# A change to a kernel

A Trainium2 kernel in Tile for eight cores. Each change is traced through the code before it is run; then its result is given, and at the end why.

## The inputs

From the reference program:

~~~python
D_MODEL = 2048
BATCH = 1
SEQ = 512
DEPTH = 1
HEAD_DIM = 128
ROPE_THETA = 10000.0
BLOCK = 128
A_PATTERNS = ((128, 1), (512, 4), (2048, 16))
A_HEADS_PER_GROUP = 4
A_GROUPS = len(A_PATTERNS)
A_HEADS = A_HEADS_PER_GROUP * A_GROUPS
A_QKV = A_HEADS * HEAD_DIM
A_OUT = A_HEADS_PER_GROUP * HEAD_DIM
B_Q_HEADS = 8
B_KV_HEADS = 2
B_GROUP = B_Q_HEADS // B_KV_HEADS
B_WINDOW = 128
B_Q = B_Q_HEADS * HEAD_DIM
B_KV = B_KV_HEADS * HEAD_DIM
IN_COLS = 3 * A_QKV + B_Q + 2 * B_KV + 2 * D_MODEL
PEER_HEADS = 8
PEER_QDIM = 256
PEER_HALF = PEER_QDIM // 2
N_KEYS = 128
N_EXPERTS = N_KEYS * N_KEYS
PEER_TOPK = 16
PEER_CHUNK = 128
PLE_DIM = 256
LN_EPS = 1e-5
DN_ALPHA = (2 * DEPTH) ** 0.25
DN_BETA = (8 * DEPTH) ** -0.25
kernel_name = "hybrid_dilated_swa_peer_deepnorm"
_drawn_inputs = setup_float32
def setup_float32(seed: int = 0) -> dict:
    key = jax.random.key(0)
    ks = jax.random.split(key, 18)
    f = jnp.float32
    def nrm(k, shape, scale):
        return jax.random.normal(k, shape, f) * scale
    return {
        "x": nrm(ks[0], (BATCH, SEQ, D_MODEL), 1.0),
        "p": nrm(ks[1], (DEPTH, BATCH, SEQ, PLE_DIM), 1.0),
        "w_in": nrm(ks[2], (DEPTH, D_MODEL, IN_COLS), D_MODEL ** -0.5),
        "sinks": nrm(ks[3], (DEPTH, B_Q_HEADS), 0.5),
        "w_branch_a": nrm(ks[4], (DEPTH, A_OUT, D_MODEL), A_OUT ** -0.5),
        "w_branch_b": nrm(ks[5], (DEPTH, B_Q, D_MODEL), B_Q ** -0.5),
        "w_out": nrm(ks[6], (DEPTH, D_MODEL, D_MODEL), DN_BETA * D_MODEL ** -0.5),
        "ln1_g": 1.0 + nrm(ks[7], (DEPTH, D_MODEL), 0.02),
        "ln1_b": nrm(ks[8], (DEPTH, D_MODEL), 0.02),
        "peer_wq": nrm(ks[9], (DEPTH, D_MODEL, PEER_HEADS * PEER_QDIM), D_MODEL ** -0.5),
        "peer_subkeys": nrm(ks[10], (DEPTH, PEER_HEADS, 2, N_KEYS, PEER_HALF), PEER_HALF ** -0.5),
        "peer_u": nrm(ks[11], (DEPTH, N_EXPERTS, D_MODEL), D_MODEL ** -0.5),
        "peer_v": nrm(ks[12], (DEPTH, N_EXPERTS, D_MODEL), DN_BETA * PEER_HEADS ** -0.5),
        "ple_gate": nrm(ks[13], (DEPTH, D_MODEL, D_MODEL), D_MODEL ** -0.5),
        "ple_proj": nrm(ks[14], (DEPTH, PLE_DIM, D_MODEL), DN_BETA * PLE_DIM ** -0.5),
        "ln2_g": 1.0 + nrm(ks[15], (DEPTH, D_MODEL), 0.02),
        "ln2_b": nrm(ks[16], (DEPTH, D_MODEL), 0.02),
    }
def setup_float32(seed=0):
    import zlib
    import numpy as np
    out = dict(_drawn_inputs(seed))
    spreads = {}
    factors = {'sinks': 8.0, 'ln2_g': 2.748, 'ln2_b': 2.901}
    for name, (base, spread) in spreads.items():
        noise = np.random.default_rng([zlib.crc32(name.encode()), seed]).standard_normal(out[name].shape)
        drawn = base * np.exp(spread * noise) if base else spread * noise
        out[name] = __import__('jax').numpy.asarray(drawn.astype(out[name].dtype))
    for name, factor in factors.items():
        out[name] = (out[name] * factor).astype(out[name].dtype)
    return out
def setup_inputs():
    return {k: jnp.asarray(v).astype(jnp.bfloat16) for k, v in setup_float32(0).items()}
~~~

## The kernel

This version passes the check below. Parts that the changes do not touch are left out, as marked.

~~~python
import numpy as np
import concourse.bass as bass
import concourse.tile as tile
from concourse import mybir
from concourse.kernels.custom_comms import mesh
BF = mybir.dt.bfloat16
F32 = mybir.dt.float32
U32 = mybir.dt.uint32
ALU = mybir.AluOpType
ACTF = mybir.ActivationFunctionType
AX = mybir.AxisListType
RG = [list(range(8))]
ALPHA = float(2.0 ** 0.25)
SCALE = float(128.0 ** -0.5)
# ... lines 15 to 29 left out
def _tables():
# ... lines 31 to 51 left out
    ident = np.eye(128, dtype=np.float32)
# ... lines 53 to 59 left out
def kernel(tc, ins, outs):
# ... lines 61 to 74 left out
    kvh = pid // 4
    x_d = ins["x"][0]
    w_d = ins["w_in"][0]
    with ExitStack() as es:
        cst = es.enter_context(tc.tile_pool(name="cst", bufs=1))
        blk = es.enter_context(tc.tile_pool(name="blk", bufs=22))
        b8 = es.enter_context(tc.tile_pool(name="b8", bufs=6))
        wk = es.enter_context(tc.tile_pool(name="wk", bufs=2))
        dr = es.enter_context(tc.tile_pool(name="dr", bufs=1, space=bass.MemoryType.DRAM))
        ps = es.enter_context(tc.tile_pool(name="ps", bufs=2, space=bass.MemoryType.PSUM))
        flip = [0]
        def evac(out, in_, scale=None, act=False):
            flip[0] += 1
            if act or flip[0] % 2:
                if scale is None:
                    nc.scalar.copy(out, in_)
                else:
                    nc.scalar.mul(out, in_, scale)
            else:
                if scale is None:
                    nc.vector.tensor_copy(out, in_)
                else:
                    nc.vector.tensor_scalar(out, in_, scale, None, ALU.mult)
        def mm():
            return ps.tile([128, 512], F32, name="mm", tag="mm", bufs=4)
        def aux():
            return ps.tile([128, 512], F32, name="aux", tag="aux", bufs=2)
        def auxt():
            return ps.tile([128, 8, 128], BF, name="auxt", tag="aux", bufs=2)
        def utr():
            return ps.tile([128, 8, 128], BF, name="utr", tag="utr", bufs=2)
# ... lines 106 to 109 left out
        def sm2(shape, dt, name):
            return wk.tile(shape, dt, name=name, tag="t2", bufs=6)
# ... lines 112 to 119 left out
        with tc.manual_schedule(engines={mybir.EngineType.PE}):
            clock = [0.0]
            later = []
            def after(delay, cost, fn):
                later.append((clock[0] + delay, len(later), cost, fn))
            def due(limit):
                while True:
                    ready = [e for e in later if e is not None and e[0] <= limit]
                    if not ready:
                        return
                    e = min(ready, key=lambda z: (z[0], z[1]))
                    later[e[1]] = None
                    clock[0] = max(clock[0], e[0]) + e[2]
                    e[3]()
            def pe(cost, fn, arrive=0.0):
                due(max(clock[0], arrive))
# ... lines 136 to 141 stand in the diff
            def fill():
                while any(e is not None for e in later):
                    nxt = min(e[0] for e in later if e is not None)
                    if nxt <= clock[0] or not fillers:
                        due(max(nxt, clock[0]))
                    else:
                        cost, fn = fillers.pop(0)
                        fn()
                        clock[0] += cost
            def pairs(ap):
                return ap.bitcast(F32)
            cc = cst.tile([128, 512], BF, name="cc")
            nc.scalar.dma_start(out=cc[:], in_=c_d[:, :])
            ident, swap, ones, iota = (cc[:, i * 128:(i + 1) * 128] for i in range(4))
            xr, wqd = [], []
            v = w_d[:, bass.ds(pid * 512, 512)].rearrange("(k p) c -> p k c", p=128)
            def load_quad(h):
                t = b4([128, 4, 512], BF, "wqd")
                nc.sync.dma_start(out=t[:], in_=v[:, h * 4:(h + 1) * 4, :])
                wqd.append(t)
            for tb in range(4):
                t = b4([128, 2048], BF, "xr")
                nc.sync.dma_start(out=t[:], in_=x_d[tb * 128:(tb + 1) * 128, :])
                xr.append(t)
# ... lines 166 to 169 left out
            def load_mat(col):
                t = b4([128, 16, 128], BF, "wm")
                nc.sync.dma_start(out=t[:], in_=w_d[:, bass.ds(col, 128)].rearrange("(k p) c -> p k c", p=128))
                return t
            def load_rows(dram, src=None):
                res = []
                v = dram.rearrange("(a c i s) n -> a i c s n", a=4, c=8, s=2)
                for h in range(2):
                    t = b4([128, 8, 256], BF, "wrows")
                    if src is not None:
                        hold(t[0:1, 0, 0:1], src)
                    for a in range(4):
                        nc.sync.dma_start(out=t[a * 32:(a + 1) * 32].rearrange("p (c s) n -> p c s n", s=2), in_=v[a][:, h * 4:(h + 1) * 4])
                    res.append(t)
                return lambda k, c: res[k // 8][:, k % 8, c * 128:(c + 1) * 128]
            def load_pair(dram, src=None):
                res = []
                v = dram.rearrange("(k p) c -> p k c", p=128)
                for h in range(2):
                    t = b4([128, 8, 256], BF, "wpair")
                    if src is not None:
                        hold(t[0:1, 0, 0:1], src)
                    nc.sync.dma_start(out=t[:], in_=v[:, h * 8:(h + 1) * 8, :])
                    res.append(t)
                return lambda k, c: res[k // 8][:, k % 8, c * 128:(c + 1) * 128]
            w_sn = load_mat(4096 + pid * 128 + kvh * 1024)
            load_quad(3)
            rp = b4([128, 2, 1024], BF, "rp")
            nc.sync.dma_start(out=rp[:, :, 0:512], in_=rope_d[:, :, :].rearrange("a p t -> p a t"))
            nc.sync.dma_start(out=rp[:, :, 512:768], in_=rope_d[:, :, bass.ds(par * 256, 256)].rearrange("a p t -> p a t"))
            nc.sync.dma_start(out=rp[:, :, 768:1024], in_=rope_d[:, :, bass.ds(256 - par * 256, 256)].rearrange("a p t -> p a t"))
            w_qB = load_mat(4608 + pid * 128)
            mb = cst.tile([128, 256], BF, name="mb")
            nc.sync.dma_start(out=mb[:], in_=mb_d[:, :])
            snk_b = cst.tile([128, 1], BF, name="snk_b")
# ... lines 205 to 211 stand in the diff
                nc.sync.dma_start(out=xo[a * 32:(a + 1) * 32], in_=xv[bass.ds(pid % 4, 1), bass.ds(kvh, 1), a].rearrange("q e j b f -> (q e j) b f"))
            gw = [load_pair(w_d[:, bass.ds(6144 + n * 2048 + pid * 256, 256)]) for n in range(2)]
            xT = [t8([128, 8, 512], BF, "xT") for _ in range(2)]
            def x_block(tb):
                for h in range(2):
                    t = utr() if h else auxt()
                    for k in range(8):
                        nc.tensor.transpose(t[:, k, :], xr[tb][:, (h * 8 + k) * 128:(h * 8 + k + 1) * 128], ident)
                    ov = xT[h][:].rearrange("p k (a m) -> p k a m", a=2)[:, :, :, tb * 64:(tb + 1) * 64]
                    evac(ov, t[:].rearrange("p k (m a) -> p k a m", a=2))
            def xall(k):
                return xT[k // 8][:, k % 8, :]
            uts, urs, wqs, after_norm = [], [], [], []
            hT = [None, None]
# ... lines 226 to 231 stand in the diff
                    if src is not None:
                        hold(ur[0:1, 0, 0:1], src)
                    v = ins["peer_u"][0][ec * 128:(ec + 1) * 128, :].rearrange("(b j) (a f) -> a j b f", b=4, a=4)
                    for a in range(4):
                        nc.sync.dma_start(out=ur[a * 32:(a + 1) * 32], in_=v[a])
                    urs.append(ur)
            def u_load():
                ec = len(uts)
# ... lines 240 to 245 stand in the diff
                for c in range(0, 8, 2):
                    nc.vector.transpose(dst[:, c:c + 2], src[:, c:c + 2])
                u_fetch()
            wo = []
            lnt = b4([128, 512], BF, "lnt")
            nc.gpsimd.memset(lnt[:], 0.0)
            for n, nm in enumerate(("ln1_g", "ln1_b")):
                for a in range(4):
                    nc.sync.dma_start(out=lnt[a * 32 + n:a * 32 + n + 1, :], in_=ins[nm][0:1, a * 512:(a + 1) * 512])
            lng = cst.tile([8, 2, 256], BF, name="lng")
            for n, nm in enumerate(("ln2_g", "ln2_b")):
                nc.sync.dma_start(out=lng[:, n, :], in_=ins[nm][0].rearrange("(d f) -> d f", d=8))
            eps = cst.tile([128, 1], F32, name="eps")
            nc.gpsimd.memset(eps[:], 1e-5)
            sel = cst.tile([8, 128], BF, name="sel")
            nc.sync.dma_start(out=sel[:], in_=sel_d[:, :])
            tok = cst.tile([128, 128], F32, name="tok")
            nc.sync.dma_start(out=tok[:], in_=tok_d[:, :])
            wba = b4([128, 4, 256], BF, "wba")
            nc.sync.dma_start(out=wba[:], in_=ins["w_branch_a"][0].rearrange("(k p) c -> p k c", p=128))
            wbb = b4([128, 8, 256], BF, "wbb")
            nc.sync.dma_start(out=wbb[:], in_=ins["w_branch_b"][0].rearrange("(k p) c -> p k c", p=128))
            for k in range(2):
                t = b4([128, 2048], BF, "wo")
                nc.sync.dma_start(out=t[:], in_=ins["w_out"][0][k * 128:(k + 1) * 128, :])
                wo.append(t)
            wop = []
            def permute_wo():
                for k in range(2):
                    t = b4([128, 16, 128], BF, "wop")
                    for e in range(2):
                        nc.gpsimd.tensor_scalar(t[:].rearrange("p (c s) (a i) -> p s c a i", s=2, a=4)[:, e],
                                                wo[k][:].rearrange("p (a c i s) -> p s c a i", a=4, c=8, s=2)[:, e], 0.5, None, ALU.mult)
                    wop.append(t)
            wbr = [wba, wbb]
            zs = t8([128, 8, 512], BF, "zs")
            zr = t8([128, 8, 512], BF, "zr")
# ... lines 283 to 287 left out
            def quad_first(tb):
                for j in range(4):
                    if tb == 0:
                        quads[j] = mm()
                    for k in range(4):
                        nc.tensor.matmul(quad_cols(quads[j][:], tb), wqd[0][:, k, j * 128:(j + 1) * 128], quad_cols(xall(k), tb), start=tb == 0 and k == 0, stop=False)
            def quad(j, part):
                q = quads[j]
                for k in range(part * 4, part * 4 + 4):
                    nc.tensor.matmul(q[:], wqd[k // 4][:, k % 4, j * 128:(j + 1) * 128], xall(k), start=False, stop=k == 15)
                if part < 3:
                    return
                nc.scalar.copy(zs[:, 2 * j, :], q[:])
                nc.vector.tensor_copy(zs[:, 2 * j + 1, 0:256], q[:, 256:512])
                nc.vector.tensor_copy(zs[:, 2 * j + 1, 256:512], q[:, 0:256])
            def single(w, dst, q):
                def part(p):
                    for k in range(p * 4, p * 4 + 4):
                        nc.tensor.matmul(q[:], w[:, k, :], xall(k), start=k == 0, stop=k == 15)
                    if p == 3:
                        nc.scalar.copy(dst, q[:])
                for p in range(4):
                    pe(1.05, lambda: part(p))
            zq = cst.tile([128, 512], BF, name="zq")
# ... lines 312 to 316 left out
            def quad_parts(part):
                for j in range(4):
                    pe(1.05, lambda: quad(j, part))
            quad_parts(1)
            quad_parts(2)
            def blocks(ap):
# ... lines 323 to 350 stand in the diff
            vB = cst.tile([128, 4, 128], BF, name="vB")
            qAt = cst.tile([128, 768], BF, name="qAt")
            kA0 = cst.tile([128, 512], BF, name="kA0")
            kA12 = cst.tile([128, 512], BF, name="kA12")
            vA0 = cst.tile([128, 4, 128], BF, name="vA0")
# ... lines 356 to 390 stand in the diff
                n = len(pieces)
# ... lines 392 to 397 stand in the diff
                    for m in range(c0, m1):
                        nc.tensor.matmul(s[:, (m - c0) * 128:(m - c0 + 1) * 128], pieces[m][0], pieces[m][1], start=True, stop=True)
                    last = m1 == n
# ... lines 401 to 434 stand in the diff
            orB = t8([128, 8, 512], BF, "orB")
            ob_v = osB[:].rearrange("p (a m) -> p a m", a=2)
            left = [4, 2]
            def done_b():
# ... lines 439 to 448 stand in the diff
                attend("b", pcs, mb[:, (0 if b else 128):256], snk[:, 0:1], ob_v[:, :, b * 64:(b + 1) * 64],
                       done_b)
            def attend_a(u):
                sl = slice(u * 128, (u + 1) * 128)
                pcs = [(qAt[:, sl], nat(kA0, kb), vA0[:, kb, :]) for kb in ((1, 2, 3) if u else (0, 1))]
                for g in (1, 2):
                    for kb in range(u + 1):
                        qo, ko = g * 256, (g - 1) * 256
# ... lines 457 to 481 stand in the diff
            sg = b4([128, 4, 2, 256], BF, "sg")
            def gate(h, n, c):
                st = [0]
                q = []
# ... lines 486 to 508 stand in the diff
            nc.sync.dma_start(out=pr[:], in_=ins["p"][0][0].rearrange("(b t) c -> t b c", t=128))
            skT = cst.tile([128, 2, 128], BF, name="skT")
            pT = cst.tile([128, 2, 512], BF, name="pT")
            xm = cst.tile([128, 16, 64], BF, name="xm")
# ... lines 513 to 518 stand in the diff
                lnf = wk.tile([128, 8, 32, 2], BF, name="lnf", tag="mg")
                nc.vector.transpose(pairs(lnf[:].rearrange("p c j s -> p (c j s)")).rearrange("p (c j) -> p c j", c=8),
                                    pairs(lnt[:]).rearrange("p (c i) -> p c i", c=8))
                nc.vector.tensor_copy(lnp[:].rearrange("p n (c s) -> p n c s", s=2), lnf[:, :, 0:2, :].rearrange("p c n s -> p n c s"))
                t = utr()
                for c in range(2):
                    nc.tensor.transpose(t[:, c, :], sk[:, c, :], ident)
                nc.scalar.copy(skT[:], t[:, 0:2, :])
            def p_table():
                t = utr()
                for tb in range(4):
                    for h in range(2):
                        nc.tensor.transpose(t[:, h * 4 + tb, :], pr[:, tb, h * 128:(h + 1) * 128], ident)
                for c in range(2):
# ... lines 533 to 540 stand in the diff
                warm = wk.tile([128, 1], F32, name="warm", tag="warm")
                nc.scalar.activation(warm[:], y[:, 0, 0:1], ACTF.Sqrt, scale=0.0)
                nc.scalar.activation(cat[:, :, 1, :], y, ACTF.Square)
                def stats():
                    st = aux()
                    for c in range(16):
                        nc.tensor.matmul(st[:, 0:2 * n], ones, cat[:, c, :, :], start=c == 0, stop=c == 15)
                    mu, e2 = st[:, 0:n], st[:, n:2 * n]
                    mv = wk.tile([128, 3, n], F32, name="mv", tag="mv")
                    nc.vector.tensor_copy(mv[:, 2, :], mu)
                    nc.vector.tensor_tensor(mv[:, 0, :], mv[:, 2, :], mv[:, 2, :], ALU.mult)
                    nc.vector.scalar_tensor_tensor(mv[:, 1, :], e2, 1e-5, mv[:, 0, :], ALU.add, ALU.subtract)
                    nc.scalar.activation(mv[:, 1, :], mv[:, 1, :], ACTF.Sqrt)
                    shp = [128, 16, n]
                    nc.vector.tensor_tensor(y, y, mv[:, 2:3, :].to_broadcast(shp), ALU.subtract)
                    nc.vector.tensor_tensor(y, y, lnp[:, gi, :].unsqueeze(2).to_broadcast(shp), ALU.mult)
                    nc.vector.reciprocal(mv[:, 1, :], mv[:, 1, :])
                    nc.vector.tensor_tensor(y, y, mv[:, 1:2, :].to_broadcast(shp), ALU.mult)
                    nc.vector.tensor_tensor(dst, y, lnp[:, gi + 1, :].unsqueeze(2).to_broadcast(shp), ALU.add)
                    after(1.5 + 0.08 * n, 0.0, cont)
                    if then is not None:
                        after(0.2, 0.3, then)
                after(1.25, 0.55, stats)
            h1f = cst.tile([128, 16, 64], F32, name="h1f")
            oA = orA[:].rearrange("p (j a) (r t) -> p j (a r) t", j=4, r=4)
            def branch(h, c, mg):
                hs = slice(h * 32, (h + 1) * 32)
                y = mm()
                for i in range(8):
                    nc.tensor.matmul(y[:, 256:512], wbr[1][:, i, c * 128:(c + 1) * 128],
                                     orB[:, i, :].rearrange("p (r t) -> p r t", r=8)[:, :, hs], start=i == 0, stop=i == 7)
# ... lines 572 to 580 stand in the diff
                    c = c2 * 2 + ci
                    for k in range(2):
                        nc.tensor.matmul(q[:, ci * 256:(ci + 1) * 256], wop[k][:, c, :], mg[:, k, :], start=k == 0, stop=k == 1)
                evac(ms[:, :, c2 * 2:c2 * 2 + 2, :], q[:].rearrange("p (c s t) -> p s c t", c=2, s=8), act=True)
            def mixed(h, mr):
                hs = slice(h * 32, (h + 1) * 32)
                q = aux()
                for r in range(8):
                    nc.tensor.matmul(q[:], ident, mr[:, r, :], start=r == 0, stop=r == 7)
                y = h1f[:, :, hs]
                nc.vector.scalar_tensor_tensor(y, xm[:, :, hs], ALPHA, q[:].rearrange("p (c t) -> p c t", c=16), ALU.mult, ALU.add)
                h1s = wk.tile([128, 16, 32], BF, name="h1s", tag="h1s", bufs=1)
                def cont():
                    hT[h] = t8([128, 8, 512], BF, "hT")
                    ag(hT[h][:], h1s[:].rearrange("p c t -> p (c t)"))
                    after(5.2, 4.2, lambda: queries(h))
                    if h == 0:
                        after_norm.append(h1s[0:1, 0, 0:1])
                        for _ in range(2):
                            u_load()
                        u_fetch()
# ... lines 602 to 604 left out
            tv = cst.tile([128, 4, 2, 16], F32, name="tv")
            ti = cst.tile([128, 4, 2, 16], U32, name="ti")
            bv = cst.tile([128, 4, 16], F32, name="bv")
            bi = cst.tile([128, 4, 16], U32, name="bi")
            gs = cst.tile([128, 4, 2], F32, name="gs")
            pk = cst.tile([128, 4, 3, 16], BF, name="pk")
            ksend = cst.tile([16, 3, 512], BF, name="ksend")
            iota16 = iota8[:, 0:16, 0]
            gr = [None, None]
            def top16(vals, idx, src, scratch):
# ... lines 615 to 621 left out
            def queries(h):
# ... lines 623 to 629 left out
                if h == 0:
                    waiting.append(lambda: scores(h, qT))
# ... lines 632 to 722 left out
            def embed_add(h, pls):
                plr = sm2([128, 8, 64], BF, "plr")
                a2a(plr[:], pls[h][:].rearrange("p s c t -> p s (c t)"))
                nc.gpsimd.tensor_scalar(hbp[:, :, h * 32:(h + 1) * 32], plr[:].rearrange("p s (c t) -> p (s c) t", c=2), 0.5, None, ALU.mult)
            on_gate = [[], []]
            gls = []
            def weigh(h, ec, gl):
                gv = gl[:, h * 256:(h + 1) * 256].rearrange("p (b r t) -> p b r t", b=2, r=8)
                nc.vector.tensor_tensor(gv, gv, gr[h][:, :, ec, :].rearrange("p r (b t) -> p b r t", b=2), ALU.mult)
            def expert(ec, h):
                q = mm()
                for k in range(16):
                    nc.tensor.matmul(q[:, 0:256], uts[ec][:, k // 2, :, k % 2], hk(h, k).rearrange("p r (b t) -> p b r t", b=2), start=k == 0, stop=k == 15)
                if ec // 4 == len(gls):
                    gls.append(b4([128, 4, 512], BF, "gl"))
                gl = gls[ec // 4][:, ec % 4, :]
                nc.scalar.activation(gl[:, h * 256:(h + 1) * 256], q[:, 0:256], ACTF.Gelu)
                if gr[h] is None:
                    on_gate[h].append(lambda: weigh(h, ec, gl))
                else:
                    weigh(h, ec, gl)
            fill()
            for h in range(2):
                mg = wk.tile([128, 2, 256], BF, name="mg", tag="mg")
                ms = t8([128, 8, 16, 32], BF, "ms")
                mr = t8([128, 8, 512], BF, "mr")
                while fillers and h == 1:
                    cost, fn = fillers.pop(0)
                    pe(cost, fn)
                for c in range(2):
                    pe(1.6, lambda c=c: branch(h, c, mg))
                if h == 0 and fillers:
                    cost, fn = fillers.pop(0)
                    pe(cost, fn)
# ... lines 757 to 762 stand in the diff
            hbp = wk.tile([128, 16, 64], BF, name="hbp", tag="ra")
            pls = [wk.tile([128, 8, 2, 32], BF, name="pls", tag="m1") for _ in range(2)]
            vt = []
            def v_fetch():
                ec = len(vt)
                if ec < 16:
                    t = b4([128, 2048], BF, "vt")
                    nc.sync.dma_start(out=t[:], in_=ins["peer_v"][0][ec * 128:(ec + 1) * 128, :])
                    vt.append(t)
            def row_tables():
                q = aux()
# ... lines 774 to 776 left out
                for e in range(2):
                    nc.gpsimd.tensor_scalar(stk[:, e, e * 16:(e + 1) * 16], tok[:, 0:16], 2048.0, None, ALU.mult)
                hb = wk.tile([128, 16, 64], BF, name="hb", tag="ra")
                nc.gpsimd.tensor_tensor(h1f[:], h1f[:], lnp[:, 1, :].unsqueeze(2).to_broadcast([128, 16, 64]), ALU.add)
                nc.gpsimd.tensor_scalar(hb[:], h1f[:], ALPHA, None, ALU.mult)
                hrow = b8.tile([64, 2048], BF, name="hrow", tag="b8")
                def second():
                    for h in range(2):
                        t = utr()
                        for c in range(8):
                            nc.tensor.transpose(t[0:64, c, :], hbp[:, h * 8 + c, :], ident)
                        evac(act=True, out=hrow[:, h * 1024:(h + 1) * 1024], in_=t[0:64, :, :].rearrange("p c d -> p (c d)"))
                    hv = hrow[:].rearrange("t (a c i s) -> t s c a i", a=4, c=8, s=2)
                    for h in range(2):
                        t = utr()
                        for c in range(8):
                            nc.tensor.transpose(t[0:64, c, :], hb[:, h * 8 + c, :], ident)
                        for e in range(2):
                            ov = hv[:, e, h * 4:(h + 1) * 4]
                            nc.vector.tensor_tensor(ov, ov, t[0:64].rearrange("t (c s) (a i) -> t s c a i", s=2, a=4)[:, e], ALU.add)
# ... lines 797 to 801 left out
                after(2.0, 2.2, second)
# ... lines 803 to 805 left out
            def next_due():
                ts = [e[0] for e in later if e is not None]
# ... lines 808 to 811 left out
            while n[1] < 16:
                while len(uts) < min(16, n[0] + 4):
                    u_load()
                if len(uts) == 16:
                    room = 22 - (16 - n[1]) - 4 - (2 if pg is not None and n[1] < 12 else 0)
                    while len(vt) < min(room, 16):
                        v_fetch()
                if n[1] == 4 and pg is None:
                    pg = load_rows(ins["ple_gate"][0])
# ... lines 821 to 826 stand in the diff
                    if n[1] in (10, 11):
                        pe(4.8, lambda c=n[1] - 10: embed(c, pls))
                        if n[1] == 11:
                            for h in range(2):
                                embed_add(h, pls)
                    if n[1] == 14:
                        pe(0.3, row_tables)
                else:
                    due(max(next_due(), clock[0]))
# ... lines 836 to 839 left out
            def v_part(b, c4, snd):
                q = mm()
                for ec in range(16):
                    if ec == 8:
                        due(clock[0] + 2.1)
                    nc.tensor.matmul(q[:], gls[ec // 4][:, ec % 4, b * 128:(b + 1) * 128], vt[ec][:, c4 * 512:(c4 + 1) * 512], start=ec == 0, stop=ec == 15)
                evac(snd[:, c4 * 512:(c4 + 1) * 512], q[:], act=True)
            def v_block(d):
                q = mm()
                for ec in range(16):
                    nc.tensor.matmul(q[:, 0:256], gls[ec // 4][:, ec % 4, 384:512], vt[ec][:, d * 256:(d + 1) * 256], start=ec == 0, stop=ec == 15)
                sd = wk.tile([128, 256], BF, name="sd", tag="m1")
                nc.scalar.copy(sd[:, 0:112], q[:, 0:112])
                nc.vector.tensor_copy(sd[:, 112:256], q[:, 112:256])
                rd = wk.tile([128, 256], BF, name="rd", tag="mg")
# ... lines 855 to 914 left out
~~~

## The check

Each version is built for the chip and then run in the instruction-level simulator with its race detector on. The run must end, and the outputs must be finite and agree with the reference within bounds. A version can fail by a data race, a semaphore race, a deadlock, NaN or inf, wrong values, a read of memory that it has not written, or a refusal by the build. The simulator fills memory that was never written with NaN and refuses most reads of bytes that still belong to an earlier tile. Tile gives a tile its slot at its first write; tiles of one tag take their slots in the order in which the code first writes them, while other ready work may be reordered; a deadlock over slots is found when the kernel is built. The race detector takes semaphore waits and drains, with what follows from them, as order. Queue order serves between TensorE's matmuls and transposes, except in the row-tile case below; on another engine it does not order a compute instruction's write after an earlier compute instruction's read, whatever the distance. It also counts as data races, when nothing orders them, two engines on one PSUM bank and 32-partition quadrant, reads included; two matmuls from different row tiles of one tiling mode into one bank and quadrant; and two Pool instructions in which different Q7 cores both read or both write the same 16 partitions, the cores being counted from each operand's start partition. A wait on an engine's compute instruction covers its earlier compute instructions. Most reads of SBUF or PSUM bytes last written under another tensor's name are refused, padding included.

## Change 1, to the kernel above

~~~diff
--- before.py
+++ after.py
@@ -136,6 +136,12 @@
                 clock[0] = max(clock[0], arrive)
                 fn()
                 clock[0] += cost
+            def after_at(t, cost, fn):
+                after(t - clock[0], cost, fn)
+            lanes = {"v": 0.0, "a": 0.0}
+            def lane(k, ready, dur):
+                lanes[k] = max(lanes[k], ready) + dur
+                return lanes[k]
             fillers = []
             def hold(dst, src):
                 nc.vector.tensor_copy(dst, src)
@@ -205,7 +211,7 @@
             nc.sync.dma_start(out=snk_b[:], in_=ins["sinks"][0:1, :].to_broadcast([128, 1]))
             ma = b4([128, 1408], BF, "ma")
             nc.sync.dma_start(out=ma[:], in_=ma_d[bass.ds(par, 1), :, :].rearrange("a p t -> p (a t)"))
-            snk = cst.tile([128, 2], F32, name="snk")
+            snk = cst.tile([128, 1], F32, name="snk")
             xo = b4([128, 2, 512], BF, "xo")
             xv = x_d.rearrange("(q b j e) (a f) -> q e a j b f", q=4, b=2, e=2, a=4)
             for a in range(4):
@@ -226,6 +232,8 @@
             def u_fetch(src=None):
                 if len(urs) < 16 and (len(urs) < 4 or after_norm):
                     ec = len(urs)
+                    if src is None and ec < 4:
+                        src = orA[0:1, 0, 0:1]
                     if src is None and 4 <= ec < 8:
                         src = after_norm[0]
                     ur = b4([128, 4, 512], BF, "ur")
@@ -240,6 +248,8 @@
                 if ec == len(urs):
                     u_fetch()
                 ut = b4([128, 8, 128, 2], BF, "ut")
+                if ec < 4:
+                    nc.vector.tensor_copy(ut[0:1, 0:8:2, 0, 0], osA[0:1, 128:132])
                 uts.append(ut)
                 dst = pairs(ut[:].rearrange("p c e s -> p (c e s)")).rearrange("p (c b j) -> p c b j", c=8, b=4)
                 src = pairs(urs[ec][:].rearrange("p b f -> p (b f)")).rearrange("p (b c i) -> p c b i", b=4, c=8)
@@ -323,28 +333,33 @@
                 return ap.rearrange("p (b a m) -> p a b m", b=4, a=2)
             def halves(ap):
                 return ap.rearrange("p (a b m) -> p a b m", a=2, b=4)
-            def roped(src, tab, dst, in_blocks):
+            have = {}
+            def roped(name, src, tab, dst, in_blocks, t0):
                 n, w = src.shape[1], src.shape[2]
-                a = wk.tile([128, 2, 768], BF, name="ra", tag="ra")
+                a = wk.tile([128, 2, 768], BF, name="ra", tag="ra") if name in ("kB", "kA12") else wk.tile([128, 2, 768], BF, name="rw", tag="w4", bufs=3)
+                t0 = lane("v", t0 + 0.3, 0.2 + n * w * 0.001)
                 for e in range(2):
                     nc.vector.tensor_tensor(a[:, e, 0:n * w].rearrange("p (n w) -> p n w", n=n), src,
                                             tab[:, e:e + 1, :].to_broadcast([128, n, w]), ALU.mult)
                 def second():
                     for c0 in range(0, n * w, 512):
                         m = min(512, n * w - c0)
-                        r = aux()
+                        r = mm() if c0 else aux()
                         nc.tensor.matmul(r[:, 0:m], ident, a[:, 0, c0:c0 + m], start=True, stop=False)
                         nc.tensor.matmul(r[:, 0:m], swap, a[:, 1, c0:c0 + m], start=False, stop=True)
                         if in_blocks:
                             nc.scalar.copy(blocks(dst), halves(r[:]))
                         else:
                             nc.scalar.copy(dst[:, c0:c0 + m], r[:, 0:m])
-                after(1.3, n * w * 0.001, second)
+                    have[name] = lane("a", clock[0] + 0.26, 0.05 + n * w * 0.0009)
+                    join(name)
+                after_at(t0 + 0.15, n * w * 0.00105, second)
             def tokens_major(src, n, o):
                 t = utr()
                 for b in range(n):
-                    nc.tensor.transpose(t[:, b, :], src[:, b * 128:(b + 1) * 128], ident)
+                    nc.tensor.transpose(t[:, b, :], src(b), ident)
                 nc.scalar.copy(o[:], t[:, 0:n, :])
+                lane("a", clock[0] + 0.26, 0.1 * n + 0.06)
             tab_t, tab_o, tab_ox = rp[:, :, 0:512], rp[:, :, 512:768], rp[:, :, 512:1024]
             qB = cst.tile([128, 512], BF, name="qB")
             kB = cst.tile([128, 512], BF, name="kB")
@@ -356,35 +371,29 @@
             vA1 = cst.tile([128, 2, 128], BF, name="vA1")
             vA2 = cst.tile([128, 2, 128], BF, name="vA2")
             zf = zrn[:].rearrange("p r t -> p (r t)")
-            def consume_a():
-                roped(zr[:, 3:4, :], tab_ox, kA0[:], True)
-                roped(zr[:, 0:3, 0:256], tab_o, qAt[:], False)
-                roped(zr[:, 4:6, 0:256], tab_o, kA12[:], False)
-                u_fetch(zr[0:1, 0, 0:1])
-                wqs.append(load_rows(ins["peer_wq"][0], zr[0:1, 0, 0:1]))
-                u_fetch(zr[0:1, 0, 0:1])
-                v_ = sm2([128, 512], BF, "v_")
-                nc.vector.tensor_copy(blocks(v_[:]), halves(zr[:, 6, :]))
-                after(1.5, 0.3, lambda: tokens_major(v_[:], 4, vA0))
-                after(0.5, 0.15, lambda: tokens_major(zr[:, 7, 0:256], 2, vA1))
+            def consume_a(t0):
+                roped("kA0", zr[:, 3:4, :], tab_ox, kA0[:], True, t0)
+                roped("qA", zr[:, 0:3, 0:256], tab_o, qAt[:], False, t0)
+                roped("kA12", zr[:, 4:6, 0:256], tab_o, kA12[:], False, t0)
+                va = sm2([128, 512], BF, "va")
+                nc.vector.tensor_copy(blocks(va[:]), halves(zr[:, 6, :]))
+                lane("v", t0, 0.2)
+                after_at(t0 + 3.5, 0.15, lambda: tokens_major(lambda b: zr[:, 7, b * 128:(b + 1) * 128], 2, vA1))
+                after_at(t0 + 3.0, 0.3, lambda: tokens_major(lambda b: va[:, b * 128:(b + 1) * 128], 4, vA0))
                 permute_wo()
-                join("a")
-            def consume_b():
+            def consume_b(t0):
                 kz = sm2([128, 512], BF, "kz")
                 nc.vector.tensor_copy(kz[:], zf[:, bass.ds(2048 + kvh * 512, 512)])
-                roped(kz[:].unsqueeze(1), tab_t, kB[:], True)
-                v_ = sm2([128, 512], BF, "v_")
+                roped("kB", kz[:].unsqueeze(1), tab_t, kB[:], True, lane("v", t0 + 0.4, 0.2))
                 vz = sm2([128, 512], BF, "vz")
-                nc.vector.tensor_copy(vz[:], zf[:, bass.ds(3072 + kvh * 512, 512)])
-                nc.vector.tensor_copy(blocks(v_[:]), halves(vz[:]))
-                after(2.5, 0.3, lambda: tokens_major(v_[:], 4, vB))
+                nc.vector.tensor_copy(blocks(vz[:]), halves(zf[:, bass.ds(3072 + kvh * 512, 512)]))
+                after_at(t0 + 5.5, 0.3, lambda: tokens_major(lambda b: vz[:, b * 128:(b + 1) * 128], 4, vB))
                 v2 = sm2([128, 256], BF, "v2")
                 nc.vector.tensor_copy(v2[:], zf[:, bass.ds(pid * 256, 256)])
-                after(2.5, 0.15, lambda: tokens_major(v2[:], 2, vA2))
-                join("b")
-            def consume_q():
-                roped(zq[:].unsqueeze(1), tab_t, qB[:], True)
-                join("q")
+                after_at(t0 + 5.6, 0.15, lambda: tokens_major(lambda b: v2[:, b * 128:(b + 1) * 128], 2, vA2))
+                lane("v", t0, 0.4)
+            def consume_q(t0):
+                roped("qB", zq[:].unsqueeze(1), tab_t, qB[:], True, t0)
             def nat(t, b):
                 return t[:, b * 128:(b + 1) * 128]
             def attend(kind, pieces, mask, init, dst, done=None):
@@ -392,6 +401,10 @@
                 w = n * 128
                 sm = wk.tile([128, 896], F32, name="sm", tag="w4", bufs=3)
                 mx = wk.tile([128, 5], F32, name="mx", tag="mx", bufs=6)
+                sink = 1 if kind == "b" else 0
+                if sink:
+                    nc.vector.tensor_copy(sm[:, w:w + 1], snk[:, 0:1])
+                t = clock[0] + 0.26
                 for c0 in range(0, n, 4):
                     s = mm()
                     m1 = min(n, c0 + 4)
@@ -401,34 +414,38 @@
                     sl = slice(c0 * 128, m1 * 128)
                     nc.vector.tensor_tensor_reduce(sm[:, sl], s[:, 0:(m1 - c0) * 128], mask[:, sl], 1.0, init if c0 == 0 else mx[:, 4:5],
                                                    ALU.add, ALU.max, mx[:, 0:1] if last else mx[:, 4:5])
+                    t = lane("v", t, 0.15 + (m1 - c0) * 0.118)
                 nc.vector.tensor_scalar(mx[:, 1:2], mx[:, 0:1], -SCALE, None, ALU.mult)
+                t = lane("v", t, 0.07)
                 pb = sm2([128, 896], BF, "pb")
-                nc.scalar.activation(pb[:, 0:w], sm[:, 0:w], ACTF.Exp, bias=mx[:, 1:2], scale=SCALE, accum_out=mx[:, 2:3])
-                if kind == "b":
-                    nc.scalar.activation(mx[:, 3:4], snk[:, 1:2], ACTF.Exp, bias=mx[:, 1:2])
-                    nc.vector.tensor_tensor(mx[:, 2:3], mx[:, 2:3], mx[:, 3:4], ALU.add)
-                nc.vector.reciprocal(mx[:, 2:3], mx[:, 2:3])
+                nc.scalar.activation(pb[:, 0:w + sink], sm[:, 0:w + sink], ACTF.Exp, bias=mx[:, 1:2], scale=SCALE, accum_out=mx[:, 2:3])
+                t = lane("a", t + 0.12, 0.27 + 0.109 * n)
                 def second():
-                    t = utr()
-                    for m in range(n):
-                        nc.tensor.transpose(t[:, m, :], pb[:, m * 128:(m + 1) * 128], ident)
+                    nc.vector.reciprocal(mx[:, 2:3], mx[:, 2:3])
+                    dg = wk.tile([128, 128], BF, name="dg", tag="ob", bufs=3)
+                    nc.vector.tensor_scalar(dg[:], ident, mx[:, 2:3], None, ALU.mult)
                     pt = sm2([128, 7, 128], BF, "pt")
-                    evac(pt[:, 0:n, :], t[:, 0:n, :])
+                    for c0 in range(0, n, 4):
+                        m1 = min(n, c0 + 4)
+                        tq = ps.tile([128, 4, 128], F32, name="tq", tag="utr", bufs=2)
+                        for m in range(c0, m1):
+                            nc.tensor.matmul(tq[:, m - c0, :], pb[:, m * 128:(m + 1) * 128], dg[:], start=True, stop=True)
+                        if m1 == 4:
+                            nc.scalar.copy(pt[:, c0:m1, :], tq[:, 0:m1 - c0, :])
+                            r = lane("a", clock[0] + 0.26, 0.48)
+                        else:
+                            nc.vector.tensor_copy(pt[:, c0:m1, :], tq[:, 0:m1 - c0, :])
+                            r = lane("v", clock[0] + 0.26, 0.1 + (m1 - c0) * 0.12)
                     def third():
                         o = aux()
                         for m in range(n):
-                            nc.tensor.matmul(o[:, 0:128], pt[:, m, :], pieces[m][2], start=m == 0, stop=m == n - 1)
-                        ob = wk.tile([128, 128], BF, name="ob", tag="ob", bufs=3)
-                        nc.vector.tensor_scalar(ob[:], o[:, 0:128], mx[:, 2:3], None, ALU.mult)
-                        def fourth():
-                            t2 = auxt()
-                            nc.tensor.transpose(t2[:, 0, :], ob[:], ident)
-                            nc.scalar.copy(dst, t2[:, 0, :] if kind == "a" else t2[:, 0, :].rearrange("p (a m) -> p a m", a=2))
-                            if done is not None:
-                                done()
-                        after(0.6 + n * 0.07, 0.07, fourth)
-                    after(0.6 + n * 0.18, n * 0.07, third)
-                after(1.2 + n * 0.35, n * 0.07, second)
+                            nc.tensor.matmul(o[:, 0:128], pieces[m][2], pt[:, m, :], start=m == 0, stop=m == n - 1)
+                        nc.scalar.copy(dst, o[:, 0:128] if kind == "a" else o[:, 0:128].rearrange("p (a m) -> p a m", a=2))
+                        lane("a", clock[0] + 0.26, 0.2)
+                        if done is not None:
+                            done()
+                    after_at(r + 0.15, n * 0.07, third)
+                after_at(t + 0.5, n * 0.07, second)
             osA = cst.tile([128, 256], BF, name="osA")
             osB = cst.tile([128, 512], BF, name="osB")
             orA = b4([128, 8, 256], BF, "orA")
@@ -439,10 +456,14 @@
                 left[0] -= 1
                 if left[0] == 0:
                     ag(orB[:], osB[:])
+                    after(4.4, 0.0, lambda: None)
             def done_a():
                 left[1] -= 1
                 if left[1] == 0:
                     ag(orA[:], osA[:])
+                    u_fetch(orA[0:1, 0, 0:1])
+                    wqs.append(load_rows(ins["peer_wq"][0], orA[0:1, 0, 0:1]))
+                    u_fetch(orA[0:1, 0, 0:1])
                     after(3.0, 0.0, lambda: None)
             def attend_b(b):
                 pcs = [(nat(qB, b), nat(kB, kb), vB[:, kb, :]) for kb in ((b - 1, b) if b else (0,))]
@@ -457,25 +478,29 @@
                         pcs.append((qAt[:, qo + u * 128:qo + (u + 1) * 128], kA12[:, ko + kb * 128:ko + (kb + 1) * 128], (vA1 if g == 1 else vA2)[:, kb, :]))
                 attend("a", pcs, ma[:, 512:1408] if u else ma[:, 0:512], -3e38, osA[:, sl],
                        done_a)
-            joined = []
-            def join(kind):
-                joined.append(kind)
-                if "a" in joined and "b" in joined and len(joined) == 2 or kind != "q" and len(joined) == 3:
-                    after(2.6, 0.4, lambda: attend_a(1))
-                    after(3.4, 0.4, lambda: attend_a(0))
-                if len(joined) == 3:
-                    for b in range(4):
-                        after(4.0 + 1.2 * b, 0.3, lambda b=b: attend_b(b))
+            started = set()
+            def join(name):
+                a, b = {"kA0", "qA", "kA12"}, {"kB", "qB"}
+                if "a" not in started and a <= set(have):
+                    started.add("a")
+                    t = max(have[k] for k in a) + 0.15
+                    after_at(t, 0.5, lambda: attend_a(1))
+                    after_at(t + 0.01, 0.28, lambda: attend_a(0))
+                if "b" not in started and b <= set(have):
+                    started.add("b")
+                    t = max(max(have[k] for k in b) + 0.15, clock[0] + 0.9)
+                    for n in range(4):
+                        after_at(t + 0.5 * n, 0.07 if n == 0 else 0.14, lambda n=n: attend_b(n))
             single(w_sn, zsn[:], aux())
             ag(zrn[:], zsn[:])
-            after(4.6, 0.0, consume_b)
+            after(4.9, 0.0, lambda t=clock[0] + 4.5: consume_b(t))
             quad_parts(3)
             a2a(zr[:], zs[:])
-            after(4.4, 0.0, consume_a)
+            after(4.9, 0.0, lambda t=clock[0] + 4.9: consume_a(t))
             single(w_qB, zq[:], mm())
-            after(0.8, 0.0, consume_q)
+            due(clock[0] - 0.5)
+            consume_q(clock[0] + 0.7)
             nc.vector.tensor_scalar(snk[:, 0:1], snk_b[:], 1.0 / SCALE, None, ALU.mult)
-            nc.vector.tensor_copy(snk[:, 1:2], snk_b[:])
             iot = cst.tile([128, 128, 8], BF, name="iot")
             nc.vector.tensor_copy(iot[:], iota.unsqueeze(2).to_broadcast([128, 128, 8]))
             iota8 = iot[:]
@@ -486,23 +511,25 @@
                 def part():
                     if st[0] == 0:
                         q.append(mm())
-                    for k in range(st[0], st[0] + 8):
+                    for k in range(st[0], st[0] + 4):
                         nc.tensor.matmul(q[0][:, 0:256], gw[n](k, c), xall(k).rearrange("p (r t) -> p r t", r=8)[:, :, h * 32:(h + 1) * 32], start=k == 0, stop=k == 15)
-                    st[0] += 8
+                    st[0] += 4
                     if st[0] == 16:
                         if h == 1 and n == 1:
                             u_load()
                         nc.scalar.activation(sg[:, n * 2 + c, h, :], q[0][:, 0:256], ACTF.Tanh, scale=0.5)
+                        if h == 1:
+                            nc.gpsimd.tensor_scalar(sg[:, n * 2 + c, h, :], sg[:, n * 2 + c, h, :], 1.0, None, ALU.add)
                 return part
             for h in range(2):
                 for n in range(2):
                     for c in range(2):
                         part = gate(h, n, c)
-                        for _ in range(2):
+                        for _ in range(4):
                             if h == 0:
-                                pe(1.05, part)
+                                pe(0.53, part)
                             else:
-                                fillers.append((1.05, part))
+                                fillers.append((0.53, part))
             sk = wk.tile([128, 2, 128], BF, name="sk", tag="m1")
             nc.sync.dma_start(out=sk[:], in_=ins["peer_subkeys"][0][0].rearrange("c n d -> n c d"))
             pr = wk.tile([128, 4, 256], BF, name="pr", tag="w4", bufs=3)
@@ -513,6 +540,7 @@
             lnp = cst.tile([128, 2, 16], F32, name="lnp")
             def tables():
                 xf = wk.tile([128, 8, 64, 2], BF, name="xf", tag="ra")
+                hold(xf[0:1, 0, 0, 0:1], osA[0:1, 128:129])
                 nc.vector.transpose(pairs(xf[:].rearrange("p c t s -> p (c t s)")).rearrange("p (c b j) -> p c b j", c=8, b=2),
                                     pairs(xo[:].rearrange("p b f -> p (b f)")).rearrange("p (b c i) -> p c b i", b=2, c=8))
                 nc.scalar.copy(xm[:].rearrange("p (c s) t -> p c s t", s=2), xf[:].rearrange("p c t s -> p c s t"))
@@ -533,8 +561,6 @@
                     for a in range(2):
                         nc.vector.tensor_copy(pT[:, c, :].rearrange("p (h a r t) -> p a r h t", h=2, a=2, r=4)[:, a],
                                               t[:, c * 4:(c + 1) * 4, :].rearrange("p r (h t a) -> p a r h t", h=2, a=2)[:, a])
-            fillers.append((0.15, tables))
-            fillers.append((0.6, p_table))
             def layer_norm(y, n, gi, dst, cont, then=None):
                 cat = wk.tile([128, 16, 2, n], BF, name="cat", tag="cat", bufs=1)
                 nc.vector.tensor_copy(cat[:, :, 0, :], y)
@@ -572,9 +598,15 @@
                 for j in range(4):
                     nc.tensor.matmul(y[:, 0:256], wbr[0][:, j, c * 128:(c + 1) * 128], oA[:, j, :, hs], start=j == 0, stop=j == 3)
                 m1 = wk.tile([128, 2, 256], BF, name="m1", tag="m1")
-                for a in range(2):
-                    nc.vector.scalar_tensor_tensor(m1[:, a, :], sg[:, a * 2 + c, h, :], 1.0, y[:, a * 256:(a + 1) * 256], ALU.add, ALU.mult)
-                nc.vector.tensor_tensor(mg[:, c, :], m1[:, 0, :], m1[:, 1, :], ALU.add)
+                if h == 0:
+                    for a in range(2):
+                        nc.vector.scalar_tensor_tensor(m1[:, a, :], sg[:, a * 2 + c, h, :], 1.0, y[:, a * 256:(a + 1) * 256], ALU.add, ALU.mult)
+                    nc.vector.tensor_tensor(mg[:, c, :], m1[:, 0, :], m1[:, 1, :], ALU.add)
+                else:
+                    ye = wk.tile([128, 2, 256], F32, name="ye", tag="ra")
+                    nc.scalar.copy(ye[:].rearrange("p a t -> p (a t)"), y[:])
+                    nc.gpsimd.tensor_tensor(m1[:], sg[:, c::2, h, :], ye[:], ALU.mult)
+                    nc.gpsimd.tensor_tensor(mg[:, c, :], m1[:, 0, :], m1[:, 1, :], ALU.add)
             def w_out_part(c2, mg, ms):
                 q = mm()
                 for ci in range(2):
@@ -757,6 +789,8 @@
                 for c2 in range(8):
                     pe(0.55, lambda c2=c2: w_out_part(c2, mg, ms))
                 a2a(mr[:], ms[:].rearrange("p s c t -> p s (c t)"))
+                if h == 0:
+                    pe(0.15, tables)
                 after(4.3 if h == 0 else 8.0, 2.1, lambda h=h, mr=mr: mixed(h, mr))
             pj = cst.tile([128, 2, 256], BF, name="pj")
             nc.sync.dma_start(out=pj[:], in_=ins["ple_proj"][0].rearrange("(k p) c -> p k c", p=128))
@@ -821,6 +855,8 @@
                 if seen[0] and n[0] < 16 and (n[0] <= n[1] or (not seen[1] and n[0] < 8)):
                     pe(2.1, lambda: expert(n[0], 0))
                     n[0] += 1
+                    if n[0] == 4:
+                        pe(0.6, p_table)
                 elif seen[1]:
                     pe(2.1, lambda: expert(n[1], 1))
                     n[1] += 1
~~~

### Trace

1. Hunks, in order.
 - `after_at`, `lane`: pure Python timing.
 - `snk` shrinks to one column.
 - `u_fetch` takes `orA` as source for ec < 4.
 - `u_load` adds a 4-element write into `ut` from `osA`.
 - `roped`: tag `ra` or `w4`, `mm()` for the second chunk, and `join(name)`.
 - `tokens_major` takes a function.
 - `consume_a/b/q` get times; fetches and `peer_wq` move to `done_a`; `va`, `vz`, `v2` use tag `t2`.
 - `attend`: sink as a column of `sm`, `dg` (tag `ob`), `tq` (tag `utr`), product turned round, `fourth` removed.
 - `join` rewritten.
 - Gates go in four parts; `sg` for h=1 gets +1 on gpsimd.
 - `tables` and `p_table` leave the fillers; `branch` for h=1 uses `ye` (tag `ra`) and gpsimd.

2. PE order. Let T be the clock after `quad_parts(2)`. `single(w_sn)` ends at T+4.2 and `consume_b` is due at T+9.1. `quad_parts(3)` ends at T+8.4 and `consume_a` is due at T+13.3. During `single(w_qB)`, `consume_b` runs at about 9.45 and kB's `second` at about 10.5. It calls `join("kB")`, defined above `single(w_sn)`, so the name exists. `due(clock[0] - 0.5)` then has nothing to run, and `consume_q` sets qB's `second` at about 15.0.

3. Is everything written before attention reads it? vB is due at 14.2, vA2 at 14.3, vA0 at 16.3, vA1 at 16.8. `join` for b fires after qB, at about 16.2, and sets attend_b(0) near 17.2. kA12 is the last of the a set, run near 19.9, so attend_a(1) falls near 20.8. All v tables are emitted earlier. `snk` is written right after `consume_q`, before any attend_b is scheduled. Closed.

4. Could `osA` or `orA` be read unwritten? `u_load` sits in the last part of the h=1, n=1 gates, so its first run is the 12th filler, about 6.4 µs of filling after the 16 h=0 parts. Those end near T+27. attend_a(1) at 20.8 reaches `third` near 26, and `due` runs events as the clock passes them, so `osA[:, 128:256]` and `ag(orA...)` precede the 12th filler by several microseconds. `done_a` makes two `ur`; the first `u_load` therefore finds `ec == 0`, `len(urs) == 2`, and its closing fetch (ec=2) reads `orA` already written. `tables` runs after `fill()`, which drains all events. Shapes: `ut[0:1, 0:8:2, 0, 0]` is [1,4], as is `osA[0:1, 128:132]`. Closed.

5. `attend` values. For b, `sm[:, w:w+1]` holds sink/SCALE, so exp(SCALE·that − max) is the sink term, and `accum_out` over w+1 columns contains it; `init=snk[:, 0:1]` keeps it in the maximum. w is at most 256 for b. For a, `sink` is 0 and w ≤ 896 fits. `tq` = pb.T @ diag(1/sum): element (key, query) is p·(1/sum of the query). `third` has lhsT = v (key, d) and rhs = pt (key, query), giving (d, query), the layout the removed transpose produced. Normalising before the product costs one bf16 rounding.

6. PSUM. `tq` is 4·128·4 = 2048 bytes, one bank, the same as `utr`. Each matmul has `start=True` on its own columns; the Trainium skill's PSUM page says `first_mm` clears bits and not data, and nothing accumulates here, so earlier columns survive. For n=7 there are two `tq`, columns 0–3 and 0–2, each read only where written. Tile orders the reads of a bank against its writers.

7. Slots of `t2` (6). kz is freed by a Vector op; vz, v2, va are freed by transposes before attend_b(0). There are six attends, each with a pb and then a pt. A one-chunk `second` frees its pb before pt's first write. For a1 (n=7), pt's first copy precedes the second chunk: could it block? The second `tq` uses the other `utr` slot, so PE finishes with pb(a1), which frees a slot for pt. No cycle. `mx` has six slots for six attends.

8. qB and kA0 are released by PE work at 15.0 and 15.7, before attend_b(0) at 17.2. Size: rw 3072 bytes under sm's 3584. `pr` now keeps one `w4` slot until `n[0] == 4`; two remain. The left-out scoring lines could use this tag too; those lines are not printed and are not guessed at. `ra`: kB and kA12, then xf, then two `ye` of 2048 bytes, under the 3072 limit; xf is released by the `xm` copy.

9. `sk` holds an `m1` slot (2) until `tables`, now after branch(0). m1 for c=0 takes the other slot, is released after the `mg` add, and c=1 takes it from the free pool. The w_out parts thus do not wait for `tables`. `lnf` (tag `mg`, 2) sits beside mg of h=0; it is released before mg of h=1 is needed. No cycle.

10. `blk` (22). The first loads make 22: 4 xr, 4 wqd, w_sn, rp, w_qB, ma, xo, 4 gw, lnt, wba, wbb, 2 wo. Then wop 2, sg, orA, two ur, two wrows make 30: xr and wqd give back eight. Two ut and two ur make 34: w_sn, w_qB, rp and ma give four, and wo two more. xo and lnt, held longer by the later `tables`, are not needed before the u_loads in `cont`, which follow `tables`.

11. `mm` (4). A gate tile may stay open over interleaved events, leaving three; attend_a(1) takes two and its Vector reads free them. Inside branch(0), one open gate leaves three. `q` of an open gate gets its remaining parts without needing more than that. Closed.

12. gpsimd work. `sg[:, c::2, h, :]` is [128,2,256], rows n·2+c for n=0,1, matching `ye` whose columns 0:256 are branch a. All operands are in SBUF and start at partition 0, so each core keeps its own 16 partitions; PSUM is read by `nc.scalar.copy` into `ye`. The +1 is applied once, only for h=1, and h=0 keeps the scalar 1.0. Legal and equal in value, up to bf16 rounding.

13. `tables` before use: `pe(0.15, tables)` precedes `after(4.3..., mixed(0))`, so xm, lnp and skT are emitted first. `p_table` runs once, at the fourth h=0 expert, before `embed` at n[1]=10 reads pT. `wqs` is filled in `done_a`, before `queries`. `consume_b`'s `halves(zf[:, bass.ds(...)])` is a register-offset view of four dimensions (128, 2, 4, 64), read as one Vector input in SBUF. Closed.

14. Weighing. No printed line leads to a failure. The riskiest new access is `osA[0:1, 128:132]` in `u_load`, closed by the 12th filler coming well after attend_a(1)'s `third`. What remains is the longer `w4` hold of `pr` across left-out lines. The forecast is a pass.

Verdict before the run: it passes the check (chance of passing: 76 in 100).

### Result

The version passed the check.

## Why change 1 passed

A near version read memory that it had not written, or went out of bounds:

~~~text
concourse.bass_interp.WorkerFailure: Worker process crashed during simulation: 1 (exit code 1), 2 (exit code 1), 4 (exit code 1), 5 (exit code 1), 6 (exit code 1), 7 (exit code 1), 8 (exit code 1)
Worker 1 raised RuntimeError: Attempt to read data for sbuf tensor xm_803 (id: 107) accessed memory that's uninitialized
(The other workers' errors are in this exception's `raised`, and on stderr.)
~~~

From that version to this one (the hunks that bear on the fault; 5 others are left out):

~~~diff
--- before.py
+++ after.py
@@ -558,5 +562,4 @@
                         nc.vector.tensor_copy(pT[:, c, :].rearrange("p (h a r t) -> p a r h t", h=2, a=2, r=4)[:, a],
                                               t[:, c * 4:(c + 1) * 4, :].rearrange("p r (h t a) -> p a r h t", h=2, a=2)[:, a])
-            fillers.append((0.15, tables))
             def layer_norm(y, n, gi, dst, cont, then=None):
                 cat = wk.tile([128, 16, 2, n], BF, name="cat", tag="cat", bufs=1)
@@ -781,4 +790,6 @@
                     pe(0.55, lambda c2=c2: w_out_part(c2, mg, ms))
                 a2a(mr[:], ms[:].rearrange("p s c t -> p s (c t)"))
+                if h == 0:
+                    pe(0.15, tables)
                 after(4.3 if h == 0 else 8.0, 2.1, lambda h=h, mr=mr: mixed(h, mr))
             pj = cst.tile([128, 2, 256], BF, name="pj")
~~~

The place most easily broken is `xm`. `tables` writes it (`nc.scalar.copy(xm[:]...`) and `mixed(0)` reads it. This version emits `pe(0.15, tables)` right after the h = 0 `a2a`, before `after(4.3 if h == 0 else 8.0, 2.1, ...)` even queues `mixed(0)`, so the write always stands first in the code.

The near version kept `fillers.append((0.15, tables))`, behind the h = 1 gate parts (sixteen of 0.53 as this version prints them). Whatever `fill()` left, less one part popped after the branches, was drained by `while fillers and h == 1`. Each of those goes through `pe`, whose `due(...)` first runs every event that has come due. With nine or more gate parts still ahead of `tables`, 9 × 0.53 = 4.77 passes 4.3, and `mixed(0)` is emitted before `tables`. How many parts `fill()` left is not printed; the message, a read of uninitialized `xm_803`, fits this order. The deciding rule comes from the code and the message: a read emitted ahead of its only write has no writer to depend on.

The five other differing hunks are left out; the two printed ones already put the write ahead of the read.

On a chip. No chip run of this version is shown, and a pass in the simulator leaves that open.

The trace in hindsight. The forecast was right. Step 13 decided it: "`pe(0.15, tables)` precedes `after(4.3..., mixed(0))`" closes the very read that failed in the near version. Step 14 named `osA` in `u_load` as the riskiest access instead; step 4 closes that one by estimated times. One count in step 5 is false: normalising before the product adds two bf16 roundings, not one, because `dg` holds 1/sum in bf16 and `pt` now holds a rounded product where it held an exact copy of `pb`; the pass shows that the bounds still hold. Step 8 left the longer `w4` hold of `pr` open because scoring lines are left out; the result settles that no deadlock follows from it.

To carry over. When Python-side scheduling decides emission order, and a table-building step sits last in a filler queue, check whether an event that reads the table can come due while that queue is still draining.
